# Opening of the expert phase: which large expert is paired with the first small one, and the order of the first up/gate steps and token preparation

A Trainium2 kernel in Tile, reviewed for correctness before it was run.

## The reference

~~~python
import jax, jax.numpy as jnp
from jax import lax
import numpy as np
D_MODEL = 1024
BATCH = 1
SEQ = 2048
DEPTH = 1
CONV_CH = D_MODEL
CONV_K = 3
GMLP_CH = D_MODEL
GMLP_GROUPS = 8
GMLP_GROUP_CH = GMLP_CH // GMLP_GROUPS
CHUNK = 128
MEM_LEN = 256
XA_HEADS = 4
XA_HEAD_DIM = D_MODEL // XA_HEADS
XA_WIDTH = XA_HEADS * XA_HEAD_DIM
N_BRANCH = 3
W_IN_SIZES = (CONV_CH, CONV_CH, CONV_CH, GMLP_CH, GMLP_CH, XA_WIDTH, N_BRANCH * D_MODEL)
W_IN_COLS = sum(W_IN_SIZES)
W_IN_SPLITS = tuple(int(s) for s in np.cumsum(W_IN_SIZES)[:-1])
N_EXPERTS = 32
TOP_K = 4
D_FF = D_MODEL
SWIGLU_LIMIT = 7.0
SWIGLU_ALPHA = 1.702
LN_EPS = 1e-5
DEEPNORM_ALPHA = (2 * DEPTH) ** 0.25
DEEPNORM_BETA = (8 * DEPTH) ** -0.25
kernel_name = "hybrid_conv_gmlp_xattn_moe_deepnorm"
def layer_norm(x, g, b):
    xf = x.astype(jnp.float32)
    mu = jnp.mean(xf, axis=-1, keepdims=True)
    xc = xf - mu
    var = jnp.mean(xc * xc, axis=-1, keepdims=True)
    y = xc * lax.rsqrt(var + LN_EPS) * g.astype(jnp.float32) + b.astype(jnp.float32)
    return y.astype(x.dtype)
def causal_depthwise_conv(u, w):
    c = u.shape[-1]
    return lax.conv_general_dilated(
        u, w[:, None, :].astype(u.dtype), window_strides=(1,),
        padding=((CONV_K - 1, 0),), dimension_numbers=("NWC", "WIO", "NWC"),
        feature_group_count=c)
def gmlp_spatial_gate(u, v, ws, bias, ln_g, ln_b):
    bsz, seq, _ = v.shape
    v = layer_norm(v, ln_g, ln_b)
    v = v.reshape(bsz, seq // CHUNK, CHUNK, GMLP_GROUPS, GMLP_GROUP_CH)
    ws_causal = jnp.tril(ws)
    f = jnp.einsum("gts,bnsgc->bntgc", ws_causal.astype(v.dtype), v)
    f = f + bias.T[None, None, :, :, None].astype(v.dtype)
    return u * f.reshape(bsz, seq, GMLP_CH)
def memory_cross_attention(q, mem_n, w_kv):
    bsz, seq, _ = q.shape
    k, v = jnp.split(mem_n @ w_kv, 2, axis=-1)
    q = q.reshape(bsz, seq, XA_HEADS, XA_HEAD_DIM)
    k = k.reshape(bsz, MEM_LEN, XA_HEADS, XA_HEAD_DIM)
    v = v.reshape(bsz, MEM_LEN, XA_HEADS, XA_HEAD_DIM)
    scores = jnp.einsum("bshd,bmhd->bhsm", q, k).astype(jnp.float32) * (XA_HEAD_DIM ** -0.5)
    probs = jax.nn.softmax(scores, axis=-1).astype(v.dtype)
    o = jnp.einsum("bhsm,bmhd->bshd", probs, v)
    return o.reshape(bsz, seq, XA_WIDTH)
def token_mix(h, mem_n, w_in, b_gate, conv_w, gmlp_ws, gmlp_b, gmlp_ln_g, gmlp_ln_b,
              w_kv, w_conv_proj, w_gmlp_proj, w_xa_proj, w_out):
    z = h @ w_in
    cb, cc, ch, gu, gv, q, gates = jnp.split(z, W_IN_SPLITS, axis=-1)
    y_conv = cb * causal_depthwise_conv(cc * ch, conv_w)
    y_gmlp = gmlp_spatial_gate(jax.nn.gelu(gu), jax.nn.gelu(gv), gmlp_ws, gmlp_b, gmlp_ln_g, gmlp_ln_b)
    y_xa = memory_cross_attention(q, mem_n, w_kv)
    g_conv, g_gmlp, g_xa = jnp.split(jax.nn.sigmoid(gates + b_gate), N_BRANCH, axis=-1)
    merged = (g_conv * (y_conv @ w_conv_proj)
              + g_gmlp * (y_gmlp @ w_gmlp_proj)
              + g_xa * (y_xa @ w_xa_proj))
    return merged @ w_out
def moe_ffn(h, w_router, b_router, w_gate_up, b_gate_up, w_down, b_down):
    bsz, seq, d = h.shape
    n_tok = bsz * seq
    hf = h.reshape(n_tok, d)
    logits = (hf @ w_router + b_router).astype(jnp.float32)
    top_vals, top_idx = lax.top_k(logits, TOP_K)
    gate = jax.nn.softmax(top_vals, axis=-1).astype(h.dtype)
    expert_flat = top_idx.reshape(-1)
    order = jnp.argsort(expert_flat)
    sorted_expert = expert_flat[order]
    sorted_token = order // TOP_K
    group_sizes = jnp.bincount(expert_flat, length=N_EXPERTS).astype(jnp.int32)
    xs = hf[sorted_token]
    gu = lax.ragged_dot(xs, w_gate_up, group_sizes) + b_gate_up[sorted_expert]
    g_lin, u_lin = jnp.split(gu, 2, axis=-1)
    g_lin = jnp.minimum(g_lin, SWIGLU_LIMIT)
    u_lin = jnp.clip(u_lin, -SWIGLU_LIMIT, SWIGLU_LIMIT)
    act = (u_lin + 1) * (g_lin * jax.nn.sigmoid(SWIGLU_ALPHA * g_lin))
    eo = lax.ragged_dot(act, w_down, group_sizes) + b_down[sorted_expert]
    eo = eo * gate.reshape(-1)[order][:, None]
    y = jnp.zeros_like(hf).at[sorted_token].add(eo)
    return y.reshape(bsz, seq, d)
def setup_inputs(seed: int = 0) -> dict:
    key = jax.random.key(seed)
    ks = jax.random.split(key, 28)
    L = DEPTH
    beta = DEEPNORM_BETA
    def nrm(k, shape, scale):
        return jax.random.normal(k, shape, jnp.float32) * scale
    w_k = nrm(ks[11], (L, D_MODEL, XA_WIDTH), D_MODEL ** -0.5)
    w_v = nrm(ks[12], (L, D_MODEL, XA_WIDTH), D_MODEL ** -0.5 * beta)
    return {
        "x": nrm(ks[0], (BATCH, SEQ, D_MODEL), 1.0),
        "mem": nrm(ks[1], (BATCH, MEM_LEN, D_MODEL), 1.0),
        "w_in": nrm(ks[2], (L, D_MODEL, W_IN_COLS), D_MODEL ** -0.5),
        "b_gate": nrm(ks[3], (L, N_BRANCH * D_MODEL), 0.01),
        "conv_w": nrm(ks[4], (L, CONV_K, CONV_CH), CONV_K ** -0.5),
        "gmlp_ws": nrm(ks[5], (L, GMLP_GROUPS, CHUNK, CHUNK), CHUNK ** -0.5),
        "gmlp_b": 1.0 + nrm(ks[6], (L, GMLP_GROUPS, CHUNK), 0.01),
        "gmlp_ln_g": 1.0 + nrm(ks[7], (L, GMLP_CH), 0.01),
        "gmlp_ln_b": nrm(ks[8], (L, GMLP_CH), 0.01),
        "mem_ln_g": 1.0 + nrm(ks[9], (L, D_MODEL), 0.01),
        "mem_ln_b": nrm(ks[10], (L, D_MODEL), 0.01),
        "w_kv": jnp.concatenate([w_k, w_v], axis=-1),
        "w_conv_proj": nrm(ks[13], (L, CONV_CH, D_MODEL), CONV_CH ** -0.5 * beta),
        "w_gmlp_proj": nrm(ks[14], (L, GMLP_CH, D_MODEL), GMLP_CH ** -0.5 * beta),
        "w_xa_proj": nrm(ks[15], (L, XA_WIDTH, D_MODEL), XA_WIDTH ** -0.5 * beta),
        "w_out": nrm(ks[16], (L, D_MODEL, D_MODEL), D_MODEL ** -0.5 * beta),
        "ln1_g": 1.0 + nrm(ks[17], (L, D_MODEL), 0.01),
        "ln1_b": nrm(ks[18], (L, D_MODEL), 0.01),
        "w_router": nrm(ks[19], (L, D_MODEL, N_EXPERTS), D_MODEL ** -0.5),
        "b_router": nrm(ks[20], (L, N_EXPERTS), 0.01),
        "w_gate_up": nrm(ks[21], (L, N_EXPERTS, D_MODEL, 2 * D_FF), D_MODEL ** -0.5 * beta),
        "b_gate_up": nrm(ks[22], (L, N_EXPERTS, 2 * D_FF), 0.01),
        "w_down": nrm(ks[23], (L, N_EXPERTS, D_FF, D_MODEL), D_FF ** -0.5 * beta),
        "b_down": nrm(ks[24], (L, N_EXPERTS, D_MODEL), 0.01),
        "ln2_g": 1.0 + nrm(ks[25], (L, D_MODEL), 0.01),
        "ln2_b": nrm(ks[26], (L, D_MODEL), 0.01),
    }
def reference(x, mem, w_in, b_gate, conv_w, gmlp_ws, gmlp_b, gmlp_ln_g, gmlp_ln_b,
              mem_ln_g, mem_ln_b, w_kv, w_conv_proj, w_gmlp_proj, w_xa_proj, w_out,
              ln1_g, ln1_b, w_router, b_router, w_gate_up, b_gate_up, w_down, b_down,
              ln2_g, ln2_b):
    for l in range(DEPTH):
        mem_n = layer_norm(mem, mem_ln_g[l], mem_ln_b[l])
        mix = token_mix(x, mem_n, w_in[l], b_gate[l], conv_w[l], gmlp_ws[l], gmlp_b[l],
                        gmlp_ln_g[l], gmlp_ln_b[l], w_kv[l], w_conv_proj[l],
                        w_gmlp_proj[l], w_xa_proj[l], w_out[l])
        x = layer_norm(DEEPNORM_ALPHA * x + mix, ln1_g[l], ln1_b[l])
        ffn = moe_ffn(x, w_router[l], b_router[l], w_gate_up[l], b_gate_up[l],
                      w_down[l], b_down[l])
        x = layer_norm(DEEPNORM_ALPHA * x + ffn, ln2_g[l], ln2_b[l])
    return x
_first_inputs = setup_inputs
def setup_inputs(seed=0):
    import zlib
    import numpy as np
    out = dict(_first_inputs(seed))
    spreads = {}
    factors = {'mem': 4.752,
     'b_gate': 8.0,
     'gmlp_b': 200.0,
     'gmlp_ln_g': 200.0,
     'gmlp_ln_b': 200.0,
     'mem_ln_g': 8.0,
     'mem_ln_b': 30.864,
     'w_kv': 4.105,
     'w_xa_proj': 4.451,
     'ln1_g': 17.857,
     'ln1_b': 16.828,
     'b_router': 24.666,
     'b_gate_up': 26.643,
     'b_down': 149.746,
     'ln2_g': 176.835,
     'ln2_b': 176.633,
     'conv_w': 3.252,
     'w_conv_proj': 3.237}
    for name, (base, spread) in spreads.items():
        noise = np.random.default_rng([zlib.crc32(name.encode()), seed]).standard_normal(out[name].shape)
        drawn = base * np.exp(spread * noise) if base else spread * noise
        out[name] = __import__('jax').numpy.asarray(drawn.astype(out[name].dtype))
    for name, factor in factors.items():
        out[name] = (out[name] * factor).astype(out[name].dtype)
    return out
_narrow_inputs = setup_inputs
def setup_inputs(seed=0):
    out = dict(_narrow_inputs(seed))
    wider = {'gmlp_b': 3.77, 'gmlp_ln_g': 5.46, 'gmlp_ln_b': 6.01, 'ln2_g': 6.31, 'ln2_b': 6.31}
    for name, times in wider.items():
        mean = out[name].mean()
        out[name] = (mean + times * (out[name] - mean)).astype(out[name].dtype)
    return out
_drawn_inputs = setup_inputs
def setup_inputs(seed=0):
    import zlib
    import numpy as np
    out = dict(_drawn_inputs(seed))
    spreads = {}
    factors = {}
    for name, (base, spread) in spreads.items():
        noise = np.random.default_rng([zlib.crc32(name.encode()), seed]).standard_normal(out[name].shape)
        drawn = base * np.exp(spread * noise) if base else spread * noise
        out[name] = __import__('jax').numpy.asarray(drawn.astype(out[name].dtype))
    for name, factor in factors.items():
        out[name] = (out[name] * factor).astype(out[name].dtype)
    return out
~~~

## The kernel before

This version passed the check below.

Parts that the change does not touch are left out, as marked.

~~~python
from contextlib import ExitStack
import concourse.bass as bass
import concourse.tile as tile
from concourse import mybir
from concourse.bass import ds
from concourse.masks import make_identity
from concourse._compat import with_exitstack
F32 = mybir.dt.float32
F32R = mybir.dt.float32r
BF16 = mybir.dt.bfloat16
I32 = mybir.dt.int32
U32 = mybir.dt.uint32
AF = mybir.ActivationFunctionType
ALU = mybir.AluOpType
AX = mybir.AxisListType
PSUM = bass.MemoryType.PSUM
P = 128
D = 1024
KT = D // P
SEQ = 2048
TC = 512
NCHUNK = SEQ // TC
NT = SEQ // P
TT = TC // P
NE = 32
TOPK = 4
MEM = 256
HEADS = 4
HD = 256
UC = 256
NU = D // UC
EPS = 1e-5
ALPHA = 2.0 ** 0.25
LIMIT = 7.0
MT = 5
DUMMY = MT * P
NROW = SEQ + DUMMY
LW = 32
LU = SEQ // P + 1
LSH = 12
NBLK = SEQ * TOPK // P + NE
CAPS = (552, 532, 476, 460, 416, 372, 344, 332, 324, 308, 304, 300, 288, 284, 272, 260,
        216, 212, 208, 196, 188, 188, 184, 176, 176, 160, 112, 104, 96, 80, 64, 52)
HALF = NE // 2
FILL = 16
LAST = 2
FIRST = HALF - 1
HEAVY = [FIRST] + [r for r in range(HALF) if r not in (FIRST, LAST)] + [LAST]
ORDER = tuple(r for i in range(HALF) for r in (NE - 1 - i, HEAVY[i]))
COL_CB, COL_CC, COL_CH, COL_GU, COL_GV, COL_Q, COL_G = (i * D for i in range(7))
class Kern:
    def __init__(self, ctx, tc, a, out, dbg=None):
        self.ctx, self.tc, self.nc, self.a, self.out, self.dbg = ctx, tc, tc.nc, a, out, dbg or {}
        self.items = []
        self.bg = []
        self.qt = []
        self.post = []
        self.scat = None
        self.loaded = False
        self.gq = []
    def split(self, hi, lo, src):
        self.nc.scalar.activation(hi, src, AF.Copy)
        self.nc.vector.tensor_tensor(lo, src, hi.bitcast(F32), ALU.subtract)
    def load_unit(self, src):
        i, self.nraw = self.nraw, (self.nraw + 1) % self.wraws
        wp, tag, bufs = (self.wp, "", 2) if i < 2 else (self.wp2, "2", self.wraws - 2)
        raw = wp.tile([P, KT, UC], F32, tag="raw" + tag, name="raw", bufs=bufs)
        if isinstance(src, tuple):
            self.nc.sync.dma_start(raw, src[0].src(*src[1:]))
        else:
            src = src.rearrange("(k p) c -> p k c", p=P)
            n = KT if self.loaded else KT // 2
            self.loaded = True
            for k in range(0, KT, n):
                self.nc.sync.dma_start(raw[:, k : k + n, :], src[:, k : k + n, :])
        return raw
    def half_unit(self):
        i, self.nhalf = self.nhalf, (self.nhalf + 1) % self.whalves
        wp, tag, bufs = (self.wp, "", 3) if i < 3 else (self.wp2, "2", self.whalves - 3)
        hi = wp.tile([P, KT // 2, UC], F32R, tag="whi" + tag, name="whi", bufs=bufs)
        lo = wp.tile([P, KT // 2, UC], F32R, tag="wlo" + tag, name="wlo", bufs=bufs)
        return hi, lo
    def split_half(self, raw, q):
        hi, lo = self.half_unit()
        self.split(hi, lo, raw[:, q * 4 : q * 4 + 4, :])
        return hi, lo
    def item(self, src, pe, epi=None, split=None, ahead=0):
        self.items.append((src, pe, epi, split or self.split_half, ahead))
    def run_items(self, first=None):
        items, self.items = self.items, []
        n = len(items)
        raws, parts = {}, {}
        wi = [i for i in range(n) if items[i][0] is not None]
        nl = ns = 0
        def load(upto):
            nonlocal nl
            while nl < min(upto, len(wi)):
                raws[wi[nl]] = self.load_unit(items[wi[nl]][0])
                nl += 1
        self.load_ahead = load
        def split(upto):
            nonlocal ns
            while ns < min(upto, 2 * len(wi)):
                load(ns // 2 + self.wraws)
                i = wi[ns // 2]
                parts.setdefault(i, []).append(items[i][3](raws[i], ns % 2))
                if ns % 2:
                    raws.pop(i)
                ns += 1
        load(first or self.wraws)
        if first is None:
            split(2)
        done = 0
        for i in range(n):
            if items[i][0] is not None:
                done += 1
                split(2 * done + self.whalves - 3 + min(items[i][4], 0))
                load(ns // 2 + self.wraws)
                split(2 * done + max(2, self.whalves - 2) + items[i][4])
            ps = items[i][1](parts.pop(i, None))
            post, self.post = self.post, []
            for f in post:
# ... lines 123 to 133 left out
    def mm_ch(self, parts, xh, xl, n, name="mm"):
        ps = self.pp.tile([P, 2, 512], F32, tag="mm", name=name)
# ... lines 136 to 150 left out
    def mm_tok(self, parts, xh, xl, name="mt"):
        ps = self.pp.tile([P, TT, UC], F32, tag="mm", name=name)
# ... lines 153 to 168 left out
    def rstd(self, pool, v, n, name, m=P):
        ve = self.nc.vector
        if n == 1:
            h = pool.tile([P, n], F32, tag=f"hv{n}", name="hv_" + name, bufs=2)[:m]
            ve.tensor_scalar(h, v, -0.5, -0.5 * EPS, ALU.mult, ALU.add)
            y = pool.tile([P, n], F32, tag=f"y{n}", name="y_" + name, bufs=2)[:m]
            s = pool.tile([P, n], F32, tag=f"s{n}", name="s_" + name, bufs=2)[:m]
# ... lines 176 to 181 left out
        hv = pool.tile([P, n], F32, tag=f"hv{n}", name="hv_" + name, bufs=2)[:m]
        ve.tensor_scalar(hv, v, EPS, None, ALU.add)
        y = pool.tile([P, n], F32, tag=f"y{n}", name="y_" + name, bufs=2)[:m]
        s = pool.tile([P, n], F32, tag=f"s{n}", name="s_" + name, bufs=2)[:m]
# ... lines 186 to 193 left out
    def ln_stats(self, pool, x, mv, name, m=P):
        ve = self.nc.vector
        st = pool.tile([P, 2, 6], F32, tag="st", name="st_" + name, bufs=2)[:m]
# ... lines 197 to 205 left out
    def constants(self):
# ... lines 207 to 209 left out
        raw = self.pa.tile([n, P], F32, tag="u", name="crows", bufs=1)
# ... lines 211 to 215 left out
        self.chan = cp.tile([P, n], F32, name="chan")
# ... lines 217 to 225 left out
    def phase_a(self):
# ... lines 227 to 231 left out
        self.cp = self.ctx.enter_context(tc.tile_pool(name="const", bufs=1))
        self.ident = self.cp.tile([P, P], F32, name="ident")
        make_identity(nc, self.ident)
        self.wp = self.ctx.enter_context(tc.tile_pool(name="wp", bufs=1))
        self.whalves, self.nhalf = 3, 0
        self.wraws, self.nraw = 2, 0
        with ExitStack() as c2:
            self.pa = pa = c2.enter_context(tc.tile_pool(name="pa", bufs=1))
            self.sm = c2.enter_context(tc.tile_pool(name="sm", bufs=1))
            self.pm = c2.enter_context(tc.tile_pool(name="pm", bufs=1))
            self.pg = c2.enter_context(tc.tile_pool(name="pg", bufs=1))
            self.pp = c2.enter_context(tc.tile_pool(name="pp", bufs=3, space=PSUM))
            self.pt = c2.enter_context(tc.tile_pool(name="pt", bufs=2, space=PSUM))
            self.wst = pa.tile([P, KT, 2, P], F32R, name="wst")
            self.b2 = pa.tile([P, KT, P], F32, name="b2")
            self.halo = pa.tile([P, KT, 2], F32, name="halo")
            self.bst = self.pg.tile([3 * NE, D], F32R, name="bst")
            self.gtt = self.pg.tile([3 * NE, TC], F32R, name="gtt")
            self.wr = pa.tile([P, KT, 2, NE], F32R, name="wr")
            self.sel2 = pa.tile([2 * NE, NE], F32, name="sel2")
            nc.vector.tensor_tensor(self.sel2, self.ident[: 2 * NE, :NE], self.ident[: 2 * NE, NE : 2 * NE], ALU.add)
            self.brt = pa.tile([P, NE], F32, name="brt")
# ... lines 254 to 276 left out
    def slot(self, tag):
        h = self.pa.tile([P, KT, TC], F32R, tag=tag + "h", name=tag + "h")
        l = self.pa.tile([P, KT, TC], F32R, tag=tag + "l", name=tag + "l")
        return h, l
    def tr_psum(self, name):
        return self.pt.tile([P, 512], F32, tag="tr", name=name)
    def load_x(self, c, eng=None):
        self.xm = self.pa.tile([P, TT, D], F32, tag="big", name="xm")
# ... lines 285 to 292 left out
    def setup_tasks(self):
        nc, a, pa = self.nc, self.a, self.pa
        te, ve, se, gp = nc.tensor, nc.vector, nc.scalar, nc.gpsimd
        S = {}
        def load_mem():
            S["m"] = pa.tile([P, TT, D], F32, tag="Bh", name="mr")
# ... lines 299 to 301 left out
        def mem_ln(t):
            m = S["m"]
            mv = self.sm.tile([P, 2], F32, tag="mv", name="mvm", bufs=2)
# ... lines 305 to 307 left out
        def mem_tr(k):
            if k == 0:
                mt = self.pm.tile([P, 2, KT, MEM], F32R, tag="M", name="memT")
# ... lines 311 to 320 left out
        def load_ws():
            S["w"] = pa.tile([P, KT, P], F32, tag="t4", name="wsr", bufs=2)
            gp.dma_start(S["w"], a["gmlp_ws"][0].rearrange("g t s -> t g s"))
            gp.affine_select(S["w"], S["w"], [[0, KT], [-1, P]], ALU.is_ge, 0.0, base=0, channel_multiplier=1)
            wrt = S["wr"] = pa.tile([P, KT, NE], F32, tag="u", name="wrt", bufs=1)
            gp.dma_start(wrt, a["w_router"][0].rearrange("(k p) e -> p k e", p=P))
            self.bcast_row(self.brt, a["b_router"][0])
        def ws_wr():
            self.split(self.wr[:, :, 0, :], self.wr[:, :, 1, :], S["wr"])
            S["f"] = pa.tile([P, KT, P], F32, tag="t4", name="wsf", bufs=2)
            S["o"] = pa.tile([P, P], F32, tag="u", name="ones", bufs=1)
            ve.memset(S["o"], 1.0)
            S["gb"] = pa.tile([P, KT, P], F32, tag="acc", name="gb")
# ... lines 334 to 345 left out
        def load_bias():
            bd = S["bd"] = pa.tile([3 * NE, D], F32, tag="acc", name="bd")
            for i in range(3):
                gp.dma_start(bd[i * NE : i * NE + NE, :], a["b_down"][0])
        def bias():
# ... lines 351 to 353 left out
            bl = pa.tile([3 * NE, D], F32, tag="t4", name="bl", bufs=2)
# ... lines 355 to 359 left out
    def setup_items(self):
# ... lines 361 to 372 left out
        def q_load(h):
            if h == 0:
                wq["raw"] = pa.tile([P, 2, KT, HD], F32, tag="big", name="wqr")
            nc.gpsimd.dma_start(wq["raw"][:, h % 2], a["w_in"][0][:, COL_Q + h * HD : COL_Q + h * HD + HD].rearrange("(k p) c -> p k c", p=P))
        def q_tr(h, i):
            if i == 0:
                wq[h] = self.pm.tile([P, 2, 2, D], F32R, tag="M", name="wqT")
# ... lines 380 to 386 left out
        def q_mm(h, i):
            t = wq[h]
            c4, c2 = divmod(i, 2)
            if c2 == 0:
                wq["s"] = pa.tile([P, 4, HD], F32, tag="t4", name="mstage", bufs=2)
# ... lines 392 to 405 left out
        def v_pe(j):
            def pe(parts):
                for h2 in range(2):
                    stage = pa.tile([P, 4, UC], F32, tag="t4", name="vstage", bufs=2)
                    hi, lo = parts[h2]
                    for hh in range(2):
                        h = 2 * h2 + hh
                        ps = self.pp.tile([P, 2, 512], F32, tag="mm", name="mvv")
# ... lines 414 to 429 left out
    def routing_init(self):
# ... lines 431 to 434 left out
        lt = pa.tile([P, NE // 2, LU, 2], I32, tag="t4", name="lt", bufs=2)
        gp.memset(lt, 0.0)
        for t in range(0, LU, MT):
            n = min(MT, LU - t)
            gp.iota(lt[:, :, t : t + n, 0], [[0, NE // 2], [P, n]], base=SEQ, channel_multiplier=1)
        lv = self.lists.rearrange("(e p t) w -> p e (t w)", e=NE, p=P)
        for h in range(2):
            gp.dma_start(lv[:, h * NE // 2 : (h + 1) * NE // 2, : 2 * LU], lt.rearrange("p e t w -> p e (t w)"))
        z = pa.tile([P, D], F32, tag="acc", name="z")
# ... lines 444 to 448 left out
        self.iota_e = cp.tile([P, NE], F32, name="iota_e")
        gp.iota(self.iota_e, [[1, NE]], base=0, channel_multiplier=0, allow_small_or_imprecise_dtypes=True)
        self.lower = cp.tile([P, P], BF16, name="lower")
        self.ones_b = cp.tile([P, P], BF16, name="ones_b")
        ve.memset(self.ones_b, 1.0)
        gp.affine_select(self.lower, self.ones_b, [[1, P]], ALU.is_gt, 0.0, base=0, channel_multiplier=-1)
        self.pad = cp.tile([P, 1], F32, name="pad")
        self.rlhs = cp.tile([NE, NE], F32, name="rlhs")
# ... lines 457 to 459 left out
        self.cum = cp.tile([P, NE], F32, name="cum")
# ... lines 461 to 470 left out
    def router_tile(self, t, ps):
        ve, sm = self.nc.vector, self.sm
        if t == 0:
            self.v8 = sm.tile([P, TT, 8], F32, tag="v8", name="v8")
            self.i8 = sm.tile([P, TT, 8], U32, tag="i8", name="i8")
        lg = sm.tile([P, NE], F32, tag="lg", name="lg", bufs=2)
# ... lines 477 to 488 left out
    def router_out(self):
        t = self.pa.tile([2 * NE, TC], F32, tag="u", name="lgs", bufs=1)
# ... lines 491 to 497 left out
    def router_top(self):
        ve, sm = self.nc.vector, self.sm
        self.v8 = sm.tile([P, TT, 8], F32, tag="v8", name="v8")
        self.i8 = sm.tile([P, TT, 8], U32, tag="i8", name="i8")
        lg = sm.tile([P, TT, NE], F32, tag="lg4", name="lg4")
# ... lines 503 to 512 left out
    def route_tasks(self, c, ts, room=None):
# ... lines 514 to 517 left out
        S = {}
        def choose():
            gt = S["gt"] = sm.tile([P, n, TOPK], F32, tag="gt", name="gt")
            ve.tensor_tensor(gt, self.v8[:, sl, :TOPK], self.v8[:, sl, 0:1].to_broadcast([P, n, TOPK]), ALU.subtract)
            se.activation(gt, gt, AF.Exp)
            idf = sm.tile([P, n, TOPK], F32, tag="idf", name="idf")
# ... lines 524 to 526 left out
            else:
                scr = self.pa.tile([P, 2, TC], F32, tag="t4", name="rscr", bufs=2)
# ... lines 529 to 540 left out
        def place():
# ... lines 542 to 546 left out
            if room is None:
                S["scr"] = self.pa.tile([P, 2, TC], F32, tag="t4", name="rscr2", bufs=2)
# ... lines 549 to 552 left out
            pf = sm.tile([P, n, TOPK], F32, tag="pf", name="pf")
            ve.tensor_reduce(pf, pq, AX.X, ALU.add)
            pi = sm.tile([P, n, TOPK], I32, tag="pi", name="pi")
            ph = sm.tile([P, n, TOPK], I32, tag="ph", name="ph")
            dst = sm.tile([P, n, TOPK], I32, tag="dst", name="dst", bufs=2)
# ... lines 558 to 560 left out
            sg = sm.tile([P, n], F32, tag="sg", name="sg")
            ve.tensor_reduce(sg, gt, AX.X, ALU.add)
            ve.reciprocal(sg, sg)
            ent = S["ent"] = sm.tile([P, n, TOPK, 2], I32, tag="ent", name="ent", bufs=2)
# ... lines 565 to 595 left out
    def yacc_init(self, c, t, r, hs=range(2)):
        nc = self.nc
        row = c * TC + t * P
        if c == NCHUNK - 1:
            ps = self.pp.tile([P, 2, 512], F32, tag="mm", name="gb")
            for h in hs:
                nc.tensor.matmul(ps[:, h, :], self.gtt[:, t * P : t * P + P], self.bst[:, h * 512 : h * 512 + 512], start=True, stop=True)
            x = r[:, t, :]
            nc.vector.scalar_tensor_tensor(x, x, ALPHA, ps.rearrange("p h c -> p (h c)"), ALU.mult, ALU.add)
            for h in hs:
                nc.scalar.dma_start(self.yacc[h][row : row + P, :], x[:, h * 512 : h * 512 + 512])
            return
        for q in hs:
            ps = self.tr_psum("gb")
            nc.tensor.matmul(ps, self.gtt[:, t * P : t * P + P], self.bst[:, q * 512 : q * 512 + 512], start=True, stop=True)
            x = r[:, t, q * 512 : q * 512 + 512]
            nc.vector.scalar_tensor_tensor(x, x, ALPHA, ps, ALU.mult, ALU.add)
            nc.sync.dma_start(self.yacc[q][row : row + P, :], x)
    def rank(self):
        nc, sm = self.nc, self.sm
        te, ve, se, gp = nc.tensor, nc.vector, nc.scalar, nc.gpsimd
        cp = self.cp
        cb = sm.tile([P, NE], BF16, tag="cb", name="cb")
        ve.tensor_copy(cb, self.cum)
        ps = self.tr_psum("cnt")
        te.matmul(ps[:, :NE], self.ones_b, cb, start=True, stop=True)
        cnt = cp.tile([P, NE], F32, name="cnt")
        ve.tensor_copy(cnt, ps[:, :NE])
        key = cp.tile([P, NE], F32, name="key")
        ve.tensor_scalar(key, cnt, float(NE), None, ALU.mult)
        ve.tensor_tensor(key, key, self.iota_e, ALU.subtract)
        tmp = cp.tile([NE, NE], F32, name="rtmp")
        col = cp.tile([NE, 4], F32, name="rcol")
        ve.tensor_tensor(tmp, key[:NE, :], self.ident[:NE, :NE], ALU.mult)
        ve.tensor_reduce(col[:, 0:1], tmp, AX.X, ALU.add)
        ve.tensor_tensor(tmp, cnt[:NE, :], self.ident[:NE, :NE], ALU.mult)
        ve.tensor_reduce(col[:, 1:2], tmp, AX.X, ALU.add)
        ve.tensor_scalar(tmp, key[:NE, :], col[:, 0:1], None, ALU.is_gt)
        ve.tensor_reduce(col[:, 2:3], tmp, AX.X, ALU.add)
        onehot = cp.tile([NE, NE], F32, name="onehot")
        ve.tensor_scalar(onehot, self.iota_e[:NE, :], col[:, 2:3], None, ALU.is_equal)
        lhs = self.rlhs
        pe = self.tr_psum("eid")
        te.matmul(pe[:NE, :NE], lhs, onehot, start=True, stop=True)
        self.eid = cp.tile([1, NE], I32, name="eid")
        ve.tensor_copy(self.eid, pe[0:1, :NE])
        self.rcol, self.onehot = col, onehot
    def moe(self, c3):
        tc = self.tc
        self.sm = c3.enter_context(tc.tile_pool(name="sm2", bufs=1))
        self.pp = c3.enter_context(tc.tile_pool(name="pp2", bufs=3, space=PSUM))
        self.pt = c3.enter_context(tc.tile_pool(name="pt2", bufs=2, space=PSUM))
        self.px = c3.enter_context(tc.tile_pool(name="px", bufs=1))
        self.wp2 = c3.enter_context(tc.tile_pool(name="wp2", bufs=1))
        self.px2 = c3.enter_context(tc.tile_pool(name="px2", bufs=1))
        self.whalves, self.nhalf = 6, 0
        self.wraws, self.nraw = 3, 0
        self.experts()
        self.overflow()
    def experts(self):
        exps = [Expert(self, r) for r in ORDER]
        l, h, nxt = exps[:3]
        l.number()
        def start(_):
            l.list()
            h.number()
            h.list()
            self.load_ahead(2)
            l.gather(0)
            h.gather(0)
            for x in (l, h):
                x.biases()
            l.tok_bias(0)
            l.prep(0)
        def prep(t):
            h.prep(t)
            if t + 2 < h.T:
                h.gather(t + 2)
        self.item(None, start)
        steps = [(x, kind, j) for x, kind, j in (
            (l, "g", 0), (l, "u", 0), (l, "g", 1), (l, "u", 1), (h, "g", 0), (h, "u", 0), (l, "g", 2), (l, "u", 2),
            (h, "g", 1), (h, "u", 1), (l, "g", 3), (l, "u", 3),
            (h, "g", 2), (l, "d", 0), (h, "u", 2), (l, "d", 1), (h, "g", 3), (l, "d", 2), (h, "u", 3), (l, "d", 3))]
        todo = {12 + n: x for n, x in nxt.schedule(8).items()}
        todo[0] = [("after", lambda: h.gather(1))]
        for t in range(h.T):
            todo.setdefault(min(1 + t, 3), []).append(("after", lambda t=t: prep(t)))
        for n, (x, kind, j) in enumerate(steps):
            self.eitem(x, kind, j, todo.get(n, ()), -2 if n < 4 else 0)
        for i, e in enumerate(exps):
            if i < 2:
                continue
            prev = exps[i - 1]
            nxt = exps[i + 1] if i + 1 < len(exps) else None
            if nxt is None:
                for j in range(NU):
                    self.eitem(prev, "d", j)
                self.last = e
                prev, todo = None, self.bulk()
            steps = [(x, kind, j) for j in range(NU) for x, kind in ((e, "g"), (e, "u"), (prev, "d")) if x is not None]
            if nxt is not None:
                todo = nxt.schedule(len(steps))
            if i == 5:
                table = self.overflow_table()
                for n, when in ((0, "after"), (1, "before"), (1, "after")):
                    todo[n].append((when, lambda: next(table)))
            for n, (x, kind, j) in enumerate(steps):
                self.eitem(x, kind, j, todo.get(n, ()))
        self.last_down(e, todo, len(steps))
        self.run_items(first=1)
    def fill(self, t):
        self.nc.gpsimd.dma_start(self.out[t * FILL : t * FILL + FILL, :], self.a["ln2_b"][0].partition_broadcast(FILL))
    def last_down(self, e, todo, n):
        te, ve = self.nc.tensor, self.nc.vector
        assert not e.half and e.T == 4
        wd = []
        S = {}
        def split(raw, q):
            i = len(wd)
            if i < 6:
                hi, lo = self.half_unit()
            else:
                if i == 6:
                    S["w"] = self.px.tile([P, 2, 2, KT // 2, UC], F32R, tag="xs" + e.cls, name="wds")
                hi, lo = S["w"][:, i - 6, 0], S["w"][:, i - 6, 1]
            self.split(hi, lo, raw[:, q * 4 : q * 4 + 4, :])
            wd.append((hi, lo))
            return hi, lo
        def bias():
            self.bb2 = self.px.tile([P, D], F32, tag="X", name="bb2")
            self.bcast_row(self.bb2, self.a["ln2_b"][0])
        for j in range(NU):
            self.item((e, "d", j), lambda w, j=j: bias() if j == 0 else None, None, split=split)
        def pe(t):
            ps = self.pp.tile([P, NU, UC], F32, tag="mm", name="ld")
            m = e.rows(t)
            for j2 in (0, 2):
                for q in range(2):
                    for j in (j2, j2 + 1):
                        hi, lo = wd[2 * j + q]
                        for kk in range(4):
                            kg = q * 4 + kk
                            first = kg == 0 and j == j2
                            last = kg == KT - 1 and j == j2 + 1
                            o = ps[:m, j, :]
                            ah, al = (e.act[:, kg, h, t * P : t * P + m] for h in range(2))
                            te.matmul(o, ah, hi[:, kk, :], start=first, stop=False)
                            te.matmul(o, ah, lo[:, kk, :], start=False, stop=False)
                            te.matmul(o, al, hi[:, kk, :], start=False, stop=last)
            run(t, "after")
            return ps
        def epi(t, ps):
            m = e.rows(t)
            z = self.acc[t][:m]
            g = e.lst[:m, t, 1:2].bitcast(F32)
            ve.scalar_tensor_tensor(z, ps[:m].rearrange("p j c -> p (j c)"), g, z, ALU.mult, ALU.add)
            self.redo(e, t, z, self.res[t % 2][:m])
            run(t, "last")
        def run(t, when):
            for w, f in todo.get(n + t, ()):
                if w == when:
                    f()
        for t in range(e.T):
            self.item(None, lambda _, t=t: pe(t), lambda ps, t=t: epi(t, ps))
    def overflow_table(self):
        nc, tc, cp = self.nc, self.tc, self.sm
        te, ve, se, gp = nc.tensor, nc.vector, nc.scalar, nc.gpsimd
        room = self.px.tile([P, 2 * UC], F32, tag="bb", name="room")[:NE]
# ... lines 764 to 767 left out
        v = cp.tile([NE, 8], F32, name="ov")
        vi = cp.tile([NE, 2], I32, name="ovi")
        vb = cp.tile([NE, 2], BF16, name="ovb")
# ... lines 771 to 794 left out
        ones = cp.tile([NE, P], F32, name="oones")
# ... lines 796 to 799 left out
        self.tabs = cp.tile([P, NBLK], F32, name="tabs")
        self.tabe = cp.tile([P, NBLK], I32, name="tabe")
        ve.tensor_copy(self.tabs, pt[:, NBLK : 2 * NBLK])
        ve.tensor_copy(self.tabe, pt[:, 2 * NBLK : 3 * NBLK])
        tot = cp.tile([1, 2], F32, name="tot")
        toti = cp.tile([1, 2], I32, name="toti")
        ve.tensor_reduce(tot[:, 0:1], pt[0:1, :NBLK], AX.X, ALU.add)
        ve.tensor_scalar(tot[:, 1:2], tot[:, 0:1], 1.0, None, ALU.min)
        ve.tensor_copy(toti, tot)
        self.iota_p = cp.tile([P, 1], F32, name="iota_p")
# ... lines 810 to 823 left out
    def block(self, i):
        e = Expert(self, None)
        e.fetch_block(i)
        e.gather(0)
        e.prep(0)
        for j in range(NU):
            self.eitem(e, "g", j)
# ... lines 831 to 834 left out
        y = self.px.tile([P, D], F32, tag="xg", name="yg", bufs=2)
        self.again(e, [y], [0])
        self.redo(e, 0, y, y)
    def eitem(self, e, kind, j, todo=(), ahead=0):
        def run(when):
            for w, f in todo:
                if w == when:
                    f()
        def pe(w):
            run("before")
            if any(w == "after" for w, _ in todo):
                self.bg.append(lambda: run("after"))
            return e.down(w, j) if kind == "d" else e.up(w, kind, j)
        def epi(ps):
# ... lines 849 to 856 left out
    def bulk(self):
        nc, sm, px = self.nc, self.sm, self.px
        ve, se, gp = nc.vector, nc.scalar, nc.gpsimd
        S = {}
# ... lines 861 to 865 left out
        def start():
            u = px.tile([P, 3, D], F32, tag="xsb", name="gby")
            v = px.tile([P, 3, D], F32, tag="actb", name="yyy")
            w = px.tile([P, 2, D], F32, tag="yra", name="yyw")
            self.g2 = u[:, 0, :]
            S["y"] = [u[:, 1, :], u[:, 2, :], v[:, 0, :], v[:, 1, :], v[:, 2, :], w[:, 0, :]]
            S["y"] += [px.tile([P, D], F32, tag="xg", name="yx", bufs=2) for _ in range(2)]
            self.acc = S["y"][:2] + [w[:, 1, :], S["y"][2]]
            self.res = [px.tile([P, D], F32, tag="yrb", name="res"), S["y"][3]]
# ... lines 875 to 877 left out
        def mean(i):
            y1 = S["y"][(2 * i + 1) % 8]
            mv = sm.tile([P, 2, 2], F32, tag="mvb", name="mvb", bufs=2)
            s2 = sm.tile([P, 2], F32, tag="s2b", name="s2b", bufs=2)
            nm = sm.tile([P, 1], F32, tag="nmb", name="nmb", bufs=2)
            junk = px.tile([P, D], BF16, tag="ut", name="junk", bufs=2)
# ... lines 884 to 887 left out
        def stats(i):
            y0, y1 = (S["y"][t % 8] for t in (2 * i, 2 * i + 1))
            mv, s2, nm = S[i]
            junk = px.tile([P, D], BF16, tag="ut", name="junk", bufs=2)
# ... lines 892 to 894 left out
            hv = sm.tile([P, 2], F32, tag="hvb", name="hvb", bufs=2)
            gp.tensor_scalar(hv, mv[:, :, 1], EPS, None, ALU.add)
            S[i] = mv, hv
        def root(i):
            mv, hv = S[i]
            y = sm.tile([P, 2], F32, tag="yb", name="yb", bufs=2)
            s = sm.tile([P, 2], F32, tag="sb", name="sb", bufs=2)
# ... lines 902 to 909 left out
            nmr = sm.tile([P, 2], F32, tag="nmr", name="nmr", bufs=2)
# ... lines 911 to 928 left out
        def second(i):
# ... lines 930 to 937 left out
            if i == NT // 2 - 1:
                self.again(self.last, self.acc, [3])
        todo = {0: [("last", start)]}
        for i in range(NT // 2 + 1):
            todo.setdefault(1 + i, []).extend([("after", lambda i=i: first(i)), ("last", lambda i=i: second(i))])
        return todo
    def again(self, e, ys, ts):
        for t in ts:
# ... lines 946 to 950 left out
    def redo(self, e, t, x, y):
        gp, ve, sm = self.nc.gpsimd, self.nc.vector, self.sm
        m = e.rows(t)
        if e.r is None:
            self.bb2 = self.px.tile([P, D], F32, tag="X", name="bb2")
            self.bcast_row(self.bb2, self.a["ln2_b"][0])
            self.g2 = self.px2.tile([P, D], F32, tag="acta", name="g2")
            self.bcast_row(self.g2, self.a["ln2_g"][0])
        mv = sm.tile([P, 2], F32, tag="mv1", name="mv2", bufs=2)[:m]
# ... lines 960 to 969 left out
class Chunk:
# ... lines 971 to 1067 left out
    def cc_epi(self, j):
        def epi(ps):
            self.cc = self.k.pa.tile([P, 2, TC], F32, tag="t4", name="cc", bufs=2)
            self.k.nc.scalar.activation(self.cc, ps, AF.Copy)
        return epi
    def ch_epi(self, j):
        k, pa, ve, se = self.k, self.k.pa, self.k.nc.vector, self.k.nc.scalar
        def epi(ps):
            self.acc = pa.tile([P, 2, TC], F32, tag="acc", name="acc")
            for ct in range(2):
                kk = 2 * j + ct
                u = pa.tile([P, TC + 2], F32, tag="u", name="u", bufs=1)
# ... lines 1080 to 1098 left out
    def gv_epi(self, j):
        k = self.k
        def epi(ps):
            if j == 0:
                self.gv = k.pa.tile([P, TT, D], F32, tag="big", name="gv")
# ... lines 1104 to 1107 left out
    def gv_ln(self, t):
# ... lines 1109 to 1112 left out
        mv = k.sm.tile([P, 2], F32, tag="mv", name="mvg", bufs=2)
# ... lines 1114 to 1128 left out
    def gate_epi(self, b, j):
        k = self.k
        def epi(ps):
            g = k.pa.tile([P, 2, TC], F32, tag="t4", name="gate", bufs=2)
# ... lines 1133 to 1141 left out
    def proj_epi(self, b, j):
        k, ve = self.k, self.k.nc.vector
        def epi(ps):
            if b == 0 and j == 0:
                self.M = k.pm.tile([P, KT, TC], F32, tag="M", name="M")
# ... lines 1147 to 1160 left out
            if b == 2 and j == NU - 1:
                self.r = k.pm.tile([P, TT, D], F32, tag="M", name="r")
                k.nc.gpsimd.dma_start(self.r, k.a["x"][0, self.c * TC : self.c * TC + TC].rearrange("(t p) d -> p t d", p=P))
                self.lw = k.pa.tile([P, 2, D], F32, tag="big", name="lw")
# ... lines 1165 to 1167 left out
    def spatial(self, j, ct, half):
        k, te, ve = self.k, self.k.nc.tensor, self.k.nc.vector
        if (ct, half) == (0, 0):
            self.ft = k.pa.tile([P, 2, TT, P], F32, tag="t4", name="ft", bufs=2)
# ... lines 1172 to 1186 left out
    def gu_epi(self, j):
        k, ve, se = self.k, self.k.nc.vector, self.k.nc.scalar
        def epi(ps):
            if j == 0:
                self.gm = k.slot("A")
            gs = k.pa.tile([P, 2, TC], F32, tag="t4", name="gelu", bufs=2)
# ... lines 1193 to 1199 left out
    def sc_epi(self, h):
        k, ve, se = self.k, self.k.nc.vector, self.k.nc.scalar
        def epi(ps):
            if h == 0:
                self.p = k.pa.tile([P, TT, D], F32, tag="big", name="probs")
            nm = k.sm.tile([P, TT], F32, tag="nm", name="nm", bufs=2)
            sm = k.sm.tile([P, TT], F32, tag="es", name="es", bufs=2)
# ... lines 1207 to 1249 left out
    def wo_item(self, j):
        k = self.k
        def split(raw, q):
# ... lines 1253 to 1263 left out
            self.wo[j] = self.wo[j] or []
            self.wo[j].append((hi, lo))
            return hi, lo
        k.item(k.a["w_out"][0][:, j * UC : j * UC + UC], lambda w: None, None, split=split)
    def last_pe(self, t):
        k, te = self.k, self.k.nc.tensor
        def pe(_):
            ps = k.pp.tile([P, NU, UC], F32, tag="mm", name="lo")
# ... lines 1272 to 1298 left out
    def choose(self, t):
        k = self.k
        if t % 2 == 0:
            self.room = k.pa.tile([P, 2, TC], F32, tag="t4", name="rscr", bufs=2)
        self.rt[t] = k.route_tasks(self.c, [t], self.room[:, t % 2, :])
        self.rt[t][0]()
    def evict(self, t, ps, h):
# ... lines 1306 to 1308 left out
        if h == 0:
            self.st = k.sm.tile([P, 2, 6], F32, tag="st", name="st_1", bufs=2)
        ve.bn_stats(self.st[:, h, :], x)
    def last_epi(self, t):
        k, ve = self.k, self.k.nc.vector
        def epi(ps):
# ... lines 1315 to 1317 left out
            mv = k.sm.tile([P, 2], F32, tag="mv", name="mv1", bufs=2)
# ... lines 1319 to 1342 left out
    def ln1(self, t):
        k = self.k
        x = self.r[:, t, :]
        mv = k.sm.tile([P, 2], F32, tag="mv", name="mv1", bufs=2)
# ... lines 1347 to 1366 left out
class Expert:
    def __init__(self, k, r):
        self.k, self.r = k, r
        self.acc = None
        self.xg = {}
        self.cls = "a" if r is None or r < HALF else "b"
        C = self.C = P if r is None else CAPS[r]
        self.T = -(-C // P)
# ... lines 1375 to 1382 left out
        h = -(-C // n // 4) * 4
        self.sub = [(i * h, min(C, i * h + h)) for i in range(n)]
    def schedule(self, n):
        todo = {i: [] for i in range(n)}
        todo[0].append(("before", self.fetch))
        for t in range(self.T):
            g = min(1 + 2 * t, n - 4 + t // 2)
            p = min(5 + 2 * t if self.T < 4 else 4 + 2 * t, n - 1)
            todo[g].append(("before", lambda t=t: self.gather(t)))
            todo[p].append(("after", lambda t=t: self.prep(t)))
        if self.tok:
            todo[n - 1].append(("before", lambda: self.tok_bias(0)))
        return todo
    def fetch(self):
        self.number()
# ... lines 1398 to 1402 left out
    def list(self):
        k, nc = self.k, self.k.nc
        self.lst = k.cp.tile([P, SEQ // P, 2], I32, tag="lst", name="lst", bufs=3)
        src = k.lists.rearrange("(e p t) w -> e p (t w)", e=NE, p=P)[ds(self.reg, 1), :, : 2 * (LU - 1)]
        nc.sync.dma_start(self.lst.rearrange("p t w -> p (t w)"), src.rearrange("a p x -> (a p) x"))
    def biases(self):
# ... lines 1409 to 1414 left out
        self.bgu = k.sm.tile([P, 2 * KT], F32, tag="bgu", name="bgu", bufs=3)
        nc.sync.dma_start(self.bgu, a["b_gate_up"][0][ds(self.reg, 1), :].rearrange("a (k p) -> p (a k)", p=P), allow_slow_non_contiguous=True)
        nc.gpsimd.tensor_scalar(self.bgu[:, KT:], self.bgu[:, KT:], 1.0, None, ALU.add)
        self.xs = k.px.tile([P, KT, 2, self.C], F32R, tag="xs" + self.cls, name="xs")
    def both(self, name):
        c = P // 2 if self.half else self.C
        flat = self.k.px.tile([P, KT * 2 * c], F32R, tag=name + self.cls, name=name)
        return flat.rearrange("p (k h c) -> p k h c", k=KT, h=2)
    def tok_bias(self, j):
        k = self.k
        self.bt = k.px.tile([P, 2, UC], F32, tag="bb", name="bb")
# ... lines 1426 to 1429 left out
    def fetch_block(self, i):
# ... lines 1431 to 1434 left out
        dst = k.sm.tile([P, 1], I32, tag="odst", name="odst")
        pi = k.sm.tile([P, 1], I32, tag="opi", name="opi")
        ph = k.sm.tile([P, 1], I32, tag="oph", name="oph")
        st = k.sm.tile([P, 1], F32, tag="ost", name="ost")
# ... lines 1439 to 1444 left out
        self.lst = k.sm.tile([P, 1, 2], I32, tag="olst", name="olst")
# ... lines 1446 to 1456 left out
    def rows(self, t):
        return min(P, self.C - t * P)
    def gather(self, t):
        k, nc = self.k, self.k.nc
        m = self.rows(t)
        xg = self.xg[t] = k.px.tile([P, D], F32, tag="xg", name="xg", bufs=2)
        nc.gpsimd.indirect_dma_start(
            out=xg[:m, :], out_offset=None, in_=k.x1d[:],
            in_offset=bass.IndirectOffsetOnAxis(ap=self.lst[:m, t, 0:1], axis=0))
    def prep(self, t):
        k, nc = self.k, self.k.nc
        m = self.rows(t)
# ... lines 1469 to 1475 left out
    def up(self, parts, kind, j):
# ... lines 1477 to 1480 left out
        pss = [k.pp.tile([P, 2, 512], F32, tag="mm", name="up") for _ in self.sub]
# ... lines 1482 to 1500 left out
    def tok_up(self, parts, kind, j):
        k, te = self.k, self.k.nc.tensor
        C = self.C
# ... lines 1504 to 1507 left out
        ps = k.pp.tile([P, 2, 512], F32, tag="mm", name="tu")
# ... lines 1509 to 1531 left out
    def tok_gate_epi(self, ps, j):
        k = self.k
        X = k.px.tile([P, UC], F32, tag="X", name="Xt")
        X = self.X = X[: self.C, :]
        self.tok_biased(X, ps, self.bt[:, 0, :])
        k.nc.vector.tensor_scalar(X, X, LIMIT, None, ALU.min)
        k.nc.scalar.activation(X, X, AF.Gelu_apprx_sigmoid)
    def tok_up_epi(self, ps, j):
        k, ve = self.k, self.k.nc.vector
        t = k.px.tile([P, 512], F32, tag="ut", name="ut", bufs=2)[: self.C, :UC]
        self.tok_biased(t, ps, self.bt[:, 1, :])
        if j + 1 < NU:
            self.tok_bias(j + 1)
        ve.tensor_scalar(t, t, LIMIT, -LIMIT, ALU.min, ALU.max)
        ve.scalar_tensor_tensor(t, t, 1.0, self.X, ALU.add, ALU.mult)
        def turn():
            C = self.C
# ... lines 1549 to 1552 left out
            k.split(self.act[:, kk, 0, :C], self.act[:, kk, 1, :C], pt[:, :2, :C])
        k.post.append(turn)
    def biased(self, t, ps, ct, b, hi_lim, lo_lim, n):
        ve, se = self.k.nc.vector, self.k.nc.scalar
        C = self.C
        if self.two:
            se.activation(t, ps[:, ct, C : 2 * C], AF.Identity, bias=b)
            ve.tensor_tensor(t, ps[:, ct, :C], t, ALU.add)
            if lo_lim is None:
                ve.tensor_scalar(t, t, hi_lim, None, ALU.min)
            else:
                ve.tensor_scalar(t, t, hi_lim, lo_lim, ALU.min, ALU.max)
        else:
            ve.tensor_scalar(t, ps[:, ct, :n], b, hi_lim, ALU.add, ALU.min)
    def gate_epi(self, pss, j):
        k, se = self.k, self.k.nc.scalar
        if self.tok:
            return self.tok_gate_epi(pss, j)
        X2 = k.px.tile([P, 2, self.C], F32, tag="X", name="X")
        self.X = []
        for (s0, s1), ps in zip(self.sub, pss):
            n = s1 - s0
            X = X2[:, :, s0:s1]
# ... lines 1576 to 1578 left out
            se.activation(X[:, :, :n], X[:, :, :n], AF.Gelu_apprx_sigmoid)
            self.X.append(X)
    def up_epi(self, pss, j):
        k, ve = self.k, self.k.nc.vector
        if self.tok:
            return self.tok_up_epi(pss, j)
        if j == 0:
            n = KT * 2 * self.FW
            flat = (k.px2 if self.cls == "a" else k.px).tile([P, n + self.half * KT * P], F32R, tag="act" + self.cls, name="act")
# ... lines 1588 to 1594 left out
        for (s0, s1), ps, X in zip(self.sub, pss, self.X):
            n = s1 - s0
            for ct in range(2):
                kk = 2 * j + ct
                b = self.bgu[:, KT + kk : KT + kk + 1]
                t = k.px.tile([P, 512], F32, tag="ut", name="ut", bufs=2)
# ... lines 1601 to 1603 left out
                else:
                    ve.scalar_tensor_tensor(t[:, :n], t[:, :n], 1.0 - LIMIT, X[:, ct, :n], ALU.max, ALU.mult)
                f = min(s1, self.F)
                if f > s0:
                    k.split(self.act[:, kk, 0, s0:f], self.act[:, kk, 1, s0:f], t[:, : f - s0])
# ... lines 1609 to 1612 left out
    def down(self, parts, j):
        k, te = self.k, self.k.nc.tensor
        T = self.T
        pss = [k.pp.tile([P, 4, UC], F32, tag="mm", name="dn") for _ in range(-(-T // 4))]
# ... lines 1617 to 1638 left out
    def down_epi(self, pss, j):
        k, nc = self.k, self.k.nc
        ve, se, gp = nc.vector, nc.scalar, nc.gpsimd
        T = self.T
        if j % 2 == 0:
            self.yr = k.px.tile([P, T, D // 2], F32, tag="yr" + ("b" if self.r is None else self.cls), name="yr")
        cs = slice(j % 2 * UC, j % 2 * UC + UC)
        for t in range(T):
# ... lines 1647 to 1651 left out
            if self.half and t == T - 1:
                lo = k.px.tile([P // 2, UC], F32, tag="ut", name="dlo", bufs=2)
# ... lines 1654 to 1678 left out
_INS = [
# ... lines 1680 to 1683 left out
def kernel(**inputs):
# ... lines 1685 to 1689 left out
    for name in _INS:
        arr = _np.ascontiguousarray(inputs[name])
        arrays[f"in_{name}"] = arr
        args[name] = nc.dram_tensor(f"in_{name}", arr.shape, mybir.dt.from_np(arr.dtype), kind="ExternalInput").ap()
    out = nc.dram_tensor("out", (NROW, D), F32, kind="ExternalOutput").ap()
# ... lines 1695 to 1699 left out
~~~

## The change

The expert phase starts with a small expert `l` and a large expert `h` interleaved, so that weight loads are covered by useful matmuls. The change makes rank 3 (capacity 460) the opening large expert instead of rank 15 (capacity 260), which gives the tensor engine more work per loaded weight early on. Rank 3 has four token tiles rather than three. One more step of `l` is therefore moved ahead of `h`'s first gate step, and the last `prep` may now run after step 4, so that all of `h`'s tokens are gathered and transposed before they are used.

~~~diff
--- before.py
+++ after.py
@@ -43,9 +43,9 @@
         216, 212, 208, 196, 188, 188, 184, 176, 176, 160, 112, 104, 96, 80, 64, 52)
 HALF = NE // 2
 FILL = 16
 LAST = 2
-FIRST = HALF - 1
+FIRST = 3
 HEAVY = [FIRST] + [r for r in range(HALF) if r not in (FIRST, LAST)] + [LAST]
 ORDER = tuple(r for i in range(HALF) for r in (NE - 1 - i, HEAVY[i]))
 COL_CB, COL_CC, COL_CH, COL_GU, COL_GV, COL_Q, COL_G = (i * D for i in range(7))
 class Kern:
@@ -672,15 +672,15 @@
             if t + 2 < h.T:
                 h.gather(t + 2)
         self.item(None, start)
         steps = [(x, kind, j) for x, kind, j in (
-            (l, "g", 0), (l, "u", 0), (l, "g", 1), (l, "u", 1), (h, "g", 0), (h, "u", 0), (l, "g", 2), (l, "u", 2),
+            (l, "g", 0), (l, "u", 0), (l, "g", 1), (l, "u", 1), (l, "g", 2), (h, "g", 0), (h, "u", 0), (l, "u", 2),
             (h, "g", 1), (h, "u", 1), (l, "g", 3), (l, "u", 3),
             (h, "g", 2), (l, "d", 0), (h, "u", 2), (l, "d", 1), (h, "g", 3), (l, "d", 2), (h, "u", 3), (l, "d", 3))]
         todo = {12 + n: x for n, x in nxt.schedule(8).items()}
         todo[0] = [("after", lambda: h.gather(1))]
         for t in range(h.T):
-            todo.setdefault(min(1 + t, 3), []).append(("after", lambda t=t: prep(t)))
+            todo.setdefault(min(1 + t, 4), []).append(("after", lambda t=t: prep(t)))
         for n, (x, kind, j) in enumerate(steps):
             self.eitem(x, kind, j, todo.get(n, ()), -2 if n < 4 else 0)
         for i, e in enumerate(exps):
             if i < 2:
~~~

## The check

The check is the build for the chip, then a run in the instruction-level simulator with its race detector on. The run must end, and the outputs must be finite and agree with the reference within bounds. The ways it can end:

A. it passes
B. a data race: two accesses to the same memory (SBUF, PSUM or DRAM) that nothing orders, a PSUM bank conflict among them
C. a semaphore race: a wait that different increments can meet, or an increment or clear that is not ordered with a wait and can change what the wait sees
D. deadlock or hang: instructions wait on each other for ever, whether the build finds the cycle, the simulator stops, or the run times out
E. NaN or inf turns up in an output or on the way
F. wrong values: finite, but they differ from the reference by more than the check allows
G. a read of memory that was never written or still holds another tile's data, or an access out of bounds
H. the build refuses the kernel: no space, an operand or instruction that the hardware rules do not allow, or a check of the builder such as low-precision accumulation
I. the chip stops the program with an error

## The review, before the run

**Order and sizes.** `HEAVY` is now 3, then 0, 1, 4 to 15, then 2. That is still 16 distinct ranks, so `ORDER` remains a permutation. `exps[:3]` are ranks 31, 3 and 30. `exps[5]` is still rank 1, and the last expert is still rank 2, so the assertion in `last_down` is untouched. Slots are sized to the largest tile of a tag and the set of experts is unchanged, so SBUF use does not grow.

**Token preparation.** `h.T` is ceil(460/128) = 4. The `prep` calls land after steps 1, 2, 3 and 4, and `(h, "g", 0)` is now step 5. The last `prep` is one step ahead of its reader, as before (step 3 against step 4). `h.gather(1)` follows step 0, `gather(2)` is issued inside `prep(0)` and `gather(3)` inside `prep(1)`. The `xg` tag has two slots, and each new gather takes the slot of a tile whose `prep` is already in the program. This is safe.

**Step list.** It still has 20 entries. Every g, u and d of `l` and every g and u of `h` appears once. `nxt.schedule(8)` still begins at step 12.

**PSUM.** `mm` has three slots of two banks. `h` g0, `h` u0 and `l` u2 can hold one each if 460 columns make one sub-block, so the matmuls alone do not jam.

**The gate result X.** This deserves the least trust. A gate epilogue leaves its result in a tile that the matching up epilogue reads.
- `tok_gate_epi` takes `k.px.tile([P, UC], F32, tag="X", name="Xt")`.
- `gate_epi` takes `k.px.tile([P, 2, self.C], F32, tag="X", name="X")`.
- Pool `px` has `bufs=1` and neither call overrides it, so both experts share one slot.

In the old list every g was followed by the same expert's u before any other g, with only `d` steps between. The new list has `(l, "g", 2), (h, "g", 0), (h, "u", 0), (l, "u", 2)`, so two gate results must be live together.

The waits are as follows:
1. `l` g2 writes Xt and holds the only X slot. Its last reader is `l` u2: `ve.scalar_tensor_tensor(t, t, 1.0, self.X, ALU.add, ALU.mult)`.
2. `h` g0 must write X2, which waits for Xt to be released, so it waits for `l` u2's epilogue.
3. `h` u0 allocates a `ut` tile for each `ct`, at least two, and `ut` has `bufs=2`. Each is filled from PSUM and then combined with `X[:, ct, :n]`, which is X2. Neither can be released before X2 exists.
4. `l` u2 needs the next `ut` tile for `self.tok_biased(t, ps, ...)`. It comes after `h` u0's tiles in code order and waits for one of them.

So Xt waits on `l` u2, `l` u2 on a `ut` slot, that slot on X2, and X2 on Xt. The cycle is closed. Reordering other ready work cannot break it, because tiles of one tag are first written in code order. If `l` did not take the token path, its ordinary gate epilogue would use the same X tag and its up epilogue the same `ut` tag, with the same result.

`self.X` is stored per expert, so Python names the right tile. A release depends on every accessor, including the later one, so Xt is not overwritten early. That argues against wrong values or a stale read; the scheduler should instead stop with no instruction it can place.

**Numerics.** The arithmetic is unchanged. Only rank order and step order move.

Chances: A 5%, B 1%, C 1%, D 88%, E 0%, F 1%, G 2%, H 2%, I 0%.

Forecast: D

## The result

The version deadlocked.

~~~text
DeadlockException: Deadlock detected!
Tile raw_20489 (needed by I-20490, InstDMACopy from kernel.py::69) is waiting for a slot of tag 'raw2' of pool 'wp2' (bufs=1); all of that tag's slots are held by raw_20304.
Tile X_20414 (needed by I-20415, InstTensorScalarPtr from kernel.py::1566) is waiting for a slot of tag 'X' (without tag= or offset=, a tile's tag is its name) of pool 'px' (bufs=1); all of that tag's slots are held by Xt_20350.
If the tiles on a line above must be live at the same time, raise bufs= for their tag or give some of them another tag.
  line 1695, in kernel: with tile.TileContext(nc) as tc:
~~~

## The repair

A later version passed the same check. Against the failing version:

~~~diff
--- before.py
+++ after.py
@@ -667,19 +667,19 @@
                 x.biases()
             l.tok_bias(0)
             l.prep(0)
         def prep(t):
             h.prep(t)
             if t + 2 < h.T:
                 h.gather(t + 2)
         self.item(None, start)
         steps = [(x, kind, j) for x, kind, j in (
-            (l, "g", 0), (l, "u", 0), (l, "g", 1), (l, "u", 1), (l, "g", 2), (h, "g", 0), (h, "u", 0), (l, "u", 2),
+            (l, "g", 0), (l, "u", 0), (l, "g", 1), (l, "u", 1), (l, "g", 2), (l, "u", 2), (h, "g", 0), (h, "u", 0),
             (h, "g", 1), (h, "u", 1), (l, "g", 3), (l, "u", 3),
             (h, "g", 2), (l, "d", 0), (h, "u", 2), (l, "d", 1), (h, "g", 3), (l, "d", 2), (h, "u", 3), (l, "d", 3))]
         todo = {12 + n: x for n, x in nxt.schedule(8).items()}
         todo[0] = [("after", lambda: h.gather(1))]
         for t in range(h.T):
             todo.setdefault(min(1 + t, 4), []).append(("after", lambda t=t: prep(t)))
         for n, (x, kind, j) in enumerate(steps):
             self.eitem(x, kind, j, todo.get(n, ()), -2 if n < 4 else 0)
         for i, e in enumerate(exps):
~~~

## Why

**The fault.** The new step list puts two gate steps before the up step that consumes the first: `(l, "g", 2), (h, "g", 0), (h, "u", 0), (l, "u", 2)`. A gate epilogue leaves its result in a tile of tag `X`, and the matching up epilogue reads it.

- `tok_gate_epi` allocates `k.px.tile([P, UC], F32, tag="X", name="Xt")`.
- `gate_epi` allocates `k.px.tile([P, 2, self.C], F32, tag="X", name="X")`.
- Neither passes `bufs`, and the message gives pool `px` as `bufs=1`.

In code order there are three events. Step indices start at 0.

1. Step 4, `l` g2, writes `Xt`. It is the last `Xt` before the first `X`, so by tag order it is `Xt_20350`, the holder.
2. Step 5, `h` g0, writes `X_20414`, the waiter. Its first writer is at line 1566, which counts out to `ve.tensor_scalar(t, ps[:, ct, :n], b, hi_lim, ALU.add, ALU.min)` in `biased`.
3. Step 7, `l` u2, holds the last read of `Xt`: `ve.scalar_tensor_tensor(t, t, 1.0, self.X, ALU.add, ALU.mult)`.

The waiter needs a release that comes only from step 7. Step 7 in turn cannot get past the waiter. That is the `X` line of the message.

**The `raw2` line.** `nraw` cycles through 3, so `raw2` serves weight units 2, 5, 8, 11 and so on. This takes one unit per step, with the loads as `run_items` prints them.

- Unit 8 is loaded in step 4's turn, before that step's epilogue, and its two halves are split in step 6's turn.
- Unit 11 is loaded in step 7's turn.

This fits the numbers: `raw_20304` comes before `Xt_20350`, and `raw_20489` after `X_20414`. So the holder is unit 8 and the waiter is unit 11. Each split ends in `self.nc.vector.tensor_tensor(lo, src, hi.bitcast(F32), ALU.subtract)`. If those subtractions stand behind the blocked line 1566 on the vector engine, unit 8 is never freed. On that reading the `raw2` line is a consequence of the `X` stall.

**What is not settled.** The message does not say what holds step 7 back. There are two candidates. One is vector work standing in order behind line 1566, which would also account for `raw2`. The other is `ut` with `bufs=2`, taken by `h` u0's tiles that need `X_20414`. No `ut` waiter is printed. Part of `run_items` is left out, so the exact place of each epilogue is inferred.

**The repair.** It changes only the step list, to `(l, "g", 2), (l, "u", 2), (h, "g", 0), (h, "u", 0)`. `Xt` now has its last reader at step 5, before `h` g0 claims the slot at step 6. Every gate is again followed by its own up step before any other gate, so one `X` slot suffices. This cures the fault rather than silencing the check: the circular order is gone and no buffer was added. The `raw2` stall went with it, although no `raw` buffer changed.

`FIRST = 3` and `min(1 + t, 4)` are both kept in the passing version, so the larger opening expert and the later `prep` are not the cause. The last `prep` still follows step 4, ahead of `h` g0.

The message suggests raising `bufs` or using another tag. A separate tag for `Xt` would cost 256 fp32 per partition, which is 1024 bytes. Whether it fits, and whether it alone would remove the deadlock, is not run.

## On a chip

The build refuses the kernel while scheduling at the exit of `TileContext`, so no program reaches the chip and nothing can go wrong there. This rests on the tool message. Nothing shown says what the same order would do with hand-written waits.

## The review in hindsight

The review forecast D and named the right tag, holder and waiter. The deciding step was comparing the two allocations and noting that "Pool `px` has `bufs=1` and neither call overrides it", then seeing that the new list puts two gate steps before `l` u2. The message confirms both tiles by name, and `Xt` confirms that `l` takes the token path.

One link is not shown by the run. The review closed the cycle through `ut` ("`l` u2 on a `ut` slot, that slot on X2") and stated it as the mechanism. The message lists no `ut` waiter. It lists `X` and `raw2`, and the review did not look at the raw weight tiles at all. `split` uses the vector engine for every half of a weight unit, and `raw2` has one slot, so a blocked vector instruction could be expected to back up the weight loads as well. The `ut` link follows from the tag-order rule and may hold, but the run does not show it. Vector work in order behind line 1566 would be another way to close the cycle.

## What to carry to other kernels

When a change reorders steps that hand a result on through a tile, list each tile's first write and last read in the new order and compare the number live at once with `bufs` for that tag. Include tiles that other code paths allocate under the same `tag=`. For a single-slot tag shared by two interleaved producers, check that each consumer comes before the next producer in code order. A deadlock message can list more than one tag: here the repair touched only the order around `X`, and the `raw2` stall went with it.
